# A change to a kernel

A Trainium2 kernel in raw Bass. Each change is traced through the code before it is run; then its result is given, and at the end why.

## The inputs

From the reference program:

~~~python
D_MODEL = 1024
BATCH = 1
SEQ = 512
DEPTH = 1
D_MIX = D_MODEL
D_S5 = D_MIX // 2
S5_GROUP = 16
N_S5_GROUPS = D_S5 // S5_GROUP
S5_STATE = 64
D_GDN = D_MIX - D_S5
GDN_HEAD_DIM = 128
N_GDN_HEADS = D_GDN // GDN_HEAD_DIM
CONV_WIDTH = 4
CHUNK = 64
D_IN = D_S5 + 4 * D_GDN + 2 * N_GDN_HEADS
N_EXPERT_GROUPS = 4
EXPERTS_PER_GROUP = 8
N_EXPERTS = N_EXPERT_GROUPS * EXPERTS_PER_GROUP
TOP_K_IN_GROUP = 2
D_EXPERT = D_MODEL // 4
N_MOD = 6
EPS = 1e-6
POOL_WIDTH = D_MODEL // 2
POOL_GROUPS = 4
POOL_GROUP_DIM = POOL_WIDTH // POOL_GROUPS
POOL_WINDOWS = (2, 4, 8, 16)
LRU_WIDTH = D_MODEL
LRU_HEADS = 16
LRU_HEAD_DIM = LRU_WIDTH // LRU_HEADS
RG_C = 8.0
IN_COLS = POOL_WIDTH + 2 * LRU_WIDTH + 2 * D_MODEL
N_GROUPS = 4
EXP_PER_GROUP = 4
N_EXP = N_GROUPS * EXP_PER_GROUP
TOP_K = 2
D_EXPERT_2 = D_MODEL // 2
_drawn_inputs = setup_inputs
def setup_inputs(seed=0):
    out = dict(first_inputs(seed))
    for name, value in second_inputs(seed + 1).items():
        if name != "x":
            out[name + "_2"] = value
    return out
def setup_inputs(seed=0):
    import zlib
    import numpy as np
    out = dict(_drawn_inputs(seed))
    spreads = {}
    factors = {'norm1_g': 4.548,
     'norm2_g': 3.514,
     'lam_re': 200.0,
     'lam_im': 3.611,
     'log_step': 3.437,
     's5_b_re': 6.56,
     's5_b_im': 21.31,
     's5_c_re': 4.607,
     's5_c_im': 21.588,
     'w_glu': 4.769,
     'b_glu': 55.818,
     'gdn_norm_g': 5.109,
     'norm1_g_2': 3.65,
     'pool_scale_2': 4.949,
     'conv_b_2': 2.999,
     'rg_b_r_2': 32.185,
     'rg_b_i_2': 8.0,
     'norm2_g_2': 2.743,
     'router_group_b_2': 5.149,
     'router_expert_b_2': 24.968,
     'norm_f_g_2': 22.9}
    for name, (base, spread) in spreads.items():
        noise = np.random.default_rng([zlib.crc32(name.encode()), seed]).standard_normal(out[name].shape)
        drawn = base * np.exp(spread * noise) if base else spread * noise
        out[name] = jnp.asarray(drawn.astype(out[name].dtype))
    for name, factor in factors.items():
        out[name] = (out[name] * factor).astype(out[name].dtype)
    return out
~~~

## The kernel

This version passes the check below. Parts that the changes do not touch are left out, as marked.

~~~python
from contextlib import ExitStack
import concourse.bass as bass
from concourse import mybir
F32 = mybir.dt.float32
I32 = mybir.dt.int32
U32 = mybir.dt.uint32
ALU = mybir.AluOpType
ACT = mybir.ActivationFunctionType
AX = mybir.AxisListType
P = 128
T = 512
NT = T // P
D = 1024
KD = D // P
HALF = 512
# ... lines 16 to 18 left out
CH = 64
NH = 4
# ... lines 21 to 34 left out
LATE = [9, 10, 11, 12, 14, 15, 16, 17]
# ... lines 36 to 69 left out
        self.steps, self.last, self.ups, self.downs = [], [], [], []
# ... lines 71 to 75 left out
        self.last = [0] * len(self.units)
# ... lines 77 to 150 left out
class Stream:
    def __init__(self, m, src):
        self.m, self.src, self.stop = m, src, len(src)
    def load(self, sp, lo, hi):
        for n in range(lo, min(hi, self.stop)):
            s, dst = n % RING, self.m.ring[:, n % RING, :]
            if self.src[n] is None:
                continue
            if n >= RING:
                sp.wait_ge(self.m.w_free[s], self.frees(n - RING))
            src = self.src[n]
            if n in LATE:
                sp.dma_start(dst.rearrange("p (c n) -> p c n", c=4), src).then_inc(self.m.w_ready[s], 16)
            else:
                sp.dma_start(dst[:, 0:src.shape[1]], src).then_inc(self.m.w_ready[s], 16)
# ... lines 166 to 178 left out
def as_columns(dve, st, out, spare, row, ident):
    by_chunk = spare.rearrange("p (k n) -> p k n", k=KD)
    st.link(dve.tensor_tensor(by_chunk, row.rearrange("p (k n) -> p k n", k=KD), rows_of(ident[:], KD), ALU.mult))
    st.link(dve.tensor_reduce(out, by_chunk, AX.X, ALU.add))
def token_mixer(nc, m, d, s5, g):
    with ExitStack() as ctx:
# ... lines 185 to 187 left out
        ps = m.mix_ps
        to_row, back, states, y_ps = ps[:, 4:8, :], ps[:, 4, :], ps[:, 5:7, :], ps[:, 7, :]
        mm, copied, term, conv, sil = (sem(n) for n in ("mm", "copied", "term", "conv", "sil"))
# ... lines 191 to 196 left out
        h4 = lambda ap: ap.rearrange("p (h n) -> p h n", h=NH)
        by_tile = lambda ap, n: ap.rearrange("p (t h n) -> p t h n", t=NT, h=NH)
        free, state = s5.c_pow[:].rearrange("p i r c -> p (i r c)"), s5.x[:]
        qk, cm, vn = by_tile(free[:, 0:1024], CH), free[:, 1024:2048].rearrange("p (b n) -> p b n", b=4), \
            free[:, 1024:2048].rearrange("p (b n) -> p b n", b=2)
        decay = free[:, 1024:1536].rearrange("p (b n) -> p b n", b=2)
        w_t = by_tile(s5.x[:].rearrange("p r n -> p (r n)"), CH)
# ... lines 204 to 206 left out
        xx = sin_at.rearrange("p (t x h n) -> p t x h n", t=NT, x=2, h=NH)
# ... lines 208 to 212 left out
        both = m.qkv[:, 0:8, :].rearrange("p k n -> p (k n)").rearrange("p (h t n) -> p h t n", h=NH, t=NT)
# ... lines 214 to 231 left out
        cmr, cx, w_ev, upd, done, zs = (sem(n) for n in ("cmr", "cx", "wev", "upd", "done", "zs"))
# ... lines 233 to 259 left out
        folded, squared, inverse, rooted, scaled, columns, scale_in, turned, a_out, a_done = \
            (sem(f"n1_{n}") for n in ("folded", "sq", "inv", "root", "scaled", "cols", "scale", "tr", "out", "done"))
# ... lines 262 to 276 left out
        t1, t2, t4, s1 = (quarter(first_slot[:, n * D:(n + 1) * D]) for n in range(4))
# ... lines 278 to 285 left out
        def multiplied(eng, q, what):
            if what == "p4":
                m.stream.wait_used(eng, IN0 + q)
            else:
                eng.wait_ge(mm, 9 + 6 * (q - 3) + ("p1", "p2", "p5", "p6", "p3", "p7").index(what) + 1)
        def added_up(eng, q, what):
            eng.wait_ge(x_out, 8 + 7 * (q - 3) + ("c11", "u2", "u4", "c12", "u3", "c22", "c21").index(what) + 1)
        def moved_out(eng, q, what):
            eng.wait_ge(rows, 4 + ((3, "p1"), (4, "p1"), (4, "p5")).index((q, what)) + 1)
        def summed(eng, q, what):
            names = [(3, n) for n in ("t1", "s1", "t2", "s2", "s4", "t4", "s3", "t3")] + [(4, n) for n in ("s1", "s2", "s4", "s3")]
            eng.wait_ge(perm_own, 16 + names.index((q, what)) + 1)
        with nc.Block() as block:
            @block.sync
            def _(sp):
                sp.dma_start(m.par[:, 0:KD], d["cols"][:, 0:KD]).then_inc(c_in, 16)
                sp.dma_start(m.par[:, KD:], d["cols"][:, KD:]).then_inc(par, 16)
                sp.dma_start(m.x[:], d["x"]).then_inc(m.x_in, 16)
                m.stream.load(sp, ADA0, IN0 + RING)
                sp.wait_ge(m.x_in, 16)
# ... lines 306 to 314 stand in the diff
                for c in (2, 3, 0, 1):
                    sp.dma_start(d["mod_rows"][1:2, c * HALF:(c + 1) * HALF], late_rows[1][32 * c:32 * c + 1, :]).then_inc(rows_st, 16)
                sp.wait_ge(rows_st, 64)
                sp.wait_ge(scale2_r, 2)
                sp.dma_start(m.mods[:, 3 * D:4 * D], d["mod_rows"][1, D:2 * D].partition_broadcast(P)).then_inc(shift_in, 16)
# ... lines 320 to 324 left out
            def _(pool):
# ... lines 326 to 329 left out
                st.link(pool.memset(m.ident[:], 0.0))
                pool.affine_select(out=m.ident[:], in_=m.ident[:], compare_op=ALU.not_equal, fill=1.0, base=0,
# ... lines 332 to 359 left out
                for r in range(4):
                    rows = slice(32 * r, 32 * r + 32)
                    for j in range(4):
                        to = s5.perm[rows, j, :].rearrange("p (g j h) -> p g j h", g=2, j=4)[:, :, j, :]
                        pool.tensor_copy(to, m.ident[rows, 32 * r:32 * r + 32].rearrange("p (g h) -> p g h", g=2))\
# ... lines 365 to 381 left out
                pool.tensor_tensor(t1, b_of[0, 1], b_of[0, 0], ALU.subtract).then_inc(perm_own, 1)
                pool.tensor_tensor(*v_sums["s1"]).then_inc(perm_own, 1)
                summed(pool, 3, "t1")
                pool.tensor_tensor(t2, b_of[1, 1], t1, ALU.subtract).then_inc(perm_own, 1)
# ... lines 386 to 395 left out
                multiplied(pool, 3, "p5")
                pool.tensor_tensor(*z_sums["s1"]).then_inc(perm_own, 1)
                multiplied(pool, 3, "p6")
                summed(pool, 4, "s1")
                pool.tensor_tensor(*z_sums["s2"]).then_inc(perm_own, 1)
                multiplied(pool, 3, "p3")
# ... lines 402 to 417 left out
            def _(dve):
# ... lines 419 to 451 left out
                def convolve(n):
# ... lines 453 to 457 left out
                    stt(o[:, 3:], z[:, :T - 3], w(0), o[:, 3:], ALU.mult, ALU.add).then_inc(conv, 1)
# ... lines 459 to 463 left out
                of_row = m.ident[:].rearrange("p (g j h) -> p j g h", g=2, j=4)
                st.link(dve.tensor_reduce(sel[:, 0, :], of_row, AX.XY, ALU.add))
                st.link(dve.tensor_reduce(sel[:, 1, :], m.ident[:].rearrange("p (r c) -> p r c", r=4), AX.X, ALU.add))
# ... lines 467 to 553 left out
                st.link(dve.tensor_reduce(s5.fold8[:], m.ident[:].rearrange("p (a e) -> p e a", a=4)[:, 0:8, :], AX.X, ALU.add))
# ... lines 555 to 581 left out
                st.link(tt(eye2, m.ident[:, 0:CH], m.ident[:, CH:P], ALU.add))
# ... lines 583 to 594 left out
                st.link(dve.tensor_copy(s5.of_time.rearrange("p j (g h) -> p j g h", g=2),
                                        m.ident[:].rearrange("p (g j h) -> p j g h", g=2, j=4)))
# ... lines 597 to 599 left out
                tt(eye_c, m.ident[:, 0:CH], m.ident[:, CH:P], ALU.add).then_inc(lvc, 1)
                for r in range(2):
                    st.link(dve.memset(pairs(s5.x[:, r, :])[:, :, 0], 0.0))
                def c11(q):
                    (to, moved), _ = ([r[:, :, h] for h in half_t] for r in rows_at[q])
                    moved_out(dve, q, "p1")
                    multiplied(dve, q, "p2")
                    tt(to, moved, both_p(1), ALU.add).then_inc(x_out, 1)
                def u2(q):
                    (_, moved), (to, _) = ([r[:, :, h] for h in half_t] for r in rows_at[q])
                    multiplied(dve, q, "p6")
# ... lines 611 to 620 left out
                def c12(q):
# ... lines 622 to 625 left out
                def u3(q):
# ... lines 627 to 633 left out
                def c21(q):
# ... lines 635 to 654 left out
                def lower(t):
# ... lines 656 to 663 left out
                    tt(xx[:, t, 1], rows_of(eye_c, NH), xx[:, t, 1], ALU.subtract).then_inc(x1, 1)
                    dve.wait_ge(egr, t + 1)
                    q = both[:, :, t, CH:3 * CH]
                    tt(q, q, h4(eg[:, t % 2, :]), ALU.mult).then_inc(qd, 1)
                def mask(i):
# ... lines 669 to 671 left out
                    tt(h4(cm[:, i % 4, :]), lt[:, t], rows_of(lvl(lv), NH), ALU.mult).then_inc(cmr, 1)
                def update(i):
# ... lines 674 to 676 left out
                    if lv < 5:
                        both = xx[:, t].rearrange("p x h n -> p (x h n)")
                        tt(both, both, b, ALU.subtract).then_inc(done, 1)
                    else:
                        tt(xx[:, t, 1], xx[:, t, 1], h4(b[:, 256:512]), ALU.subtract).then_inc(done, 1)
                        dve.wait_ge(done, i + 1)
                        c = slice(4 * t, 4 * t + 4)
                        st.link(tt(xx[:, t, 0], xx[:, t, 1], over(BETA[:, c], CH), ALU.mult))
                        tt(xx[:, t, 1], xx[:, t, 1], over(BG[:, c], CH), ALU.mult).then_inc(xs, 1)
# ... lines 686 to 699 left out
                def gate(t):
                    dve.wait_ge(o_tr, t + 1)
                    dve.wait_ge(zs, 4)
                    for a in range(2):
                        col = slice(t * P + CH * a, t * P + CH * a + CH)
                        stt(m.y_t[:, 4:8, col], h4(ps[:, 7, :])[:, :, CH * (1 - a):CH * (2 - a)], at(m.par, "gdn_g"), m.z_t[:, :, col],
# ... lines 706 to 710 left out
                def late_out(h):
                    m.stream.wait_used(dve, LATE[4 * h + 3])
# ... lines 713 to 731 left out
                c12(3)
                convolve(8)
                u3(3)
# ... lines 735 to 739 left out
                c21(3)
# ... lines 741 to 754 left out
                c12(4)
# ... lines 756 to 762 left out
                u3(4)
                c22(4)
                c21(4)
# ... lines 766 to 770 left out
                for c in range(8):
# ... lines 772 to 776 left out
                    if c == 0:
                        dve.wait_ge(val_ev, 2)
                        dve.tensor_copy(h4(vn[s, 0, :]), val_of(0)[s]).then_inc(vn_r, 1)
                        dve.wait_ge(so, 1)
                        dve.tensor_copy(state[:, 1, :], ps[:, 1, :]).then_inc(s_r, 1)
                    else:
                        dve.wait_ge(vp, c)
                        dve.wait_ge(val_ev, 2 * t + 2)
                        tt(h4(vn[s, c % 2, :]), val_of(t)[s], h4(ps[s, 2 + c % 2, :]), ALU.subtract).then_inc(vn_r, 1)
                    if 0 < c < 7:
                        dve.wait_ge(s_r, c)
                        st.link(tt(h4(state[:, (c + 1) % 2, :]), h4(state[:, c % 2, :]), over(g.gl[:, a, 4 * t:4 * t + 4], P), ALU.mult))
# ... lines 789 to 816 left out
                as_columns(dve, st, m.route_cols[:, 0, :], free[:, 0:D], m.mods[:, 4 * D:5 * D], m.ident)
                dve.wait_ge(shift_in, 16)
                as_columns(dve, st, m.route_cols[:, 1, :], free[:, 0:D], m.mods[:, 3 * D:4 * D], m.ident)
            @block.scalar
            def _(act):
                def channels_out(q):
                    product_of(act, q)
                    act.activation(m.u_t[:, q, :].rearrange("p (j n) -> p j n", j=4),
                                   ps[:, q, :].rearrange("p (n j) -> p j n", j=4), ACT.Copy).then_inc(copied, 1)
                def rows_out(q):
                    act.wait_ge(to_rows, 4)
                    act.activation(m.u_t[:, q, :].rearrange("p (i n) -> p i n", i=4), to_row[:, :, q * P:(q + 1) * P], ACT.Copy)\
                       .then_inc(rows, 1)
                def last_tap(n):
                    if n < 8:
                        product_of(act, 4 + n)
                    else:
                        added_up(act, 3, "c12" if n < 10 else "c21")
                    if 2 <= n < 10:
                        act.wait_ge(sil, n - 1)
                    act.activation(tap_sum(n), ps[:, n % 4, :] if n < 8 else v_rows[:, n - 8, :], ACT.Copy, scale=at(m.par, "conv_w")[:, 4 * n + 3:4 * n + 4])\
                       .then_inc(term, 1)
                def silu(n):
                    act.wait_ge(conv, n + 1)
# ... lines 841 to 845 left out
                def back_out(q):
                    act.wait_ge(to_ch, q + 1)
                    act.activation(m.u_t[:, q, :], back, ACT.Copy).then_inc(ch, 1)
# ... lines 849 to 852 left out
                def block_out(q, what):
                    bank, home, h = (0, 0, 1) if what == "p1" else (2, 1, 1)
                    multiplied(act, q, what)
                    act.activation(rows_at[q][home][:, :, half_t[h]], both_p(bank), ACT.Copy).then_inc(rows, 1)
# ... lines 857 to 862 left out
                def tokens_out(t):
                    act.wait_ge(vk, t + 1)
                    act.activation(v_tok[:, t, :], ps[:, 3, :], ACT.Copy).then_inc(vk_ev, 1)
                    act.activation(k_tok[:, t, :], ps[:, 7, :], ACT.Copy).then_inc(vk_ev, 1)
                    for h in range(NH):
                        n, c = slice(h * P, (h + 1) * P), 4 * t + h
                        act.activation(k_tail[:, t, n], ps[:, 7, n], ACT.Copy, scale=EKT[:, c:c + 1]).then_inc(vk_ev, 1)
                def values_out(t):
                    act.wait_ge(vals, t + 1)
                    b = 4 * min(t, 1)
                    act.activation(val_of(t), h4(ps[:, b, :]), ACT.Copy).then_inc(val_ev, 1)
                    act.activation(outer[:, :, t].rearrange("p h a c -> p a h c"),
                                   ps[:, b + 1:b + 3, 0:256].rearrange("p a (h c) -> p a h c", h=NH), ACT.Copy).then_inc(val_ev, 1)
# ... lines 876 to 887 left out
                own.link(act.activation(s5.half_pi[:], m.ones[:, 0:1], ACT.Copy, scale=TWO_PI / 4))
                def bin_copy(b):
                    act.wait_ge(bin_turned, b + 1)
                    act.activation(s5.b_in[:, 4 * b:4 * b + 4, :, :].rearrange("p i r s -> p (i r s)"), tp[:, b % 2, :], ACT.Copy)\
                       .then_inc(bin_out, 1)
                def scaled_in(t):
                    if t >= 2:
                        act.wait_ge(turned, 2 * t - 2)
                    act.activation(x_n[:, t % 2, :], m.x[:, t, :], ACT.Copy, scale=rstd[:, t:t + 1]).then_inc(scaled, 1)
                def turned_out(t):
                    for h in range(2):
                        act.wait_ge(turned, 2 * t + h + 1)
                        act.activation(m.a_t[:, 4 * h:4 * h + 4, t * P:(t + 1) * P],
                                       x_ps[:, h, :].rearrange("p (k n) -> p k n", k=4), ACT.Copy).then_inc(a_out, 1)
                def part_out(n):
# ... lines 903 to 905 left out
                    act.activation(part[:, n % 2, :], ps[:, n % 2, :], ACT.Copy).then_inc(ev, 1)
# ... lines 907 to 928 left out
                act.activation(partial, ps[:, 3, :], ACT.Copy).then_inc(gp, 1)
# ... lines 930 to 996 left out
                decays(0)
                decays(1)
                decays(2)
                decays(3)
# ... lines 1001 to 1015 stand in the diff
                    act.wait_ge(o_ev, 2 * t + 2)
                    for h in range(NH if t < NT - 1 else 2):
                        c = 4 * t + h
                        if c:
# ... lines 1020 to 1033 left out
                for c in range(8):
# ... lines 1035 to 1040 left out
                    if c:
# ... lines 1042 to 1044 left out
                        act.activation(o_tok[s, t % 2, :], ps[s, 2 + c % 2, :], ACT.Copy).then_inc(o_q, 1)
# ... lines 1046 to 1053 left out
            def _(pe):
                def bank_free(n):
                    if n >= 4:
                        pe.wait_ge(conv, n - 3)
# ... lines 1058 to 1081 left out
                def p1(q):
# ... lines 1083 to 1085 left out
                    else:
                        added_up(pe, 3, "c12")
                    block_product(0, block_of(q, 0, 0), b_of[0, 0]).then_inc(mm, 1)
                def p2(q):
                    if q == 3:
                        bank_free(9)
                    else:
                        added_up(pe, 3, "u3")
                    block_product(1, block_of(q, 0, 1), b_of[1, 0]).then_inc(mm, 1)
                def p5(q):
                    if q == 3:
                        bank_free(10)
                        summed(pe, 3, "t1")
# ... lines 1099 to 1101 left out
                    block_product(2, s1, t1).then_inc(mm, 1)
                def p6(q):
                    if q == 3:
                        bank_free(11)
                    else:
                        added_up(pe, 3, "c21")
                    summed(pe, q, "s2")
                    block_product(3, s2, t2).then_inc(mm, 1)
                def p3(q):
# ... lines 1111 to 1118 left out
                def p4(q):
                    added_up(pe, q, "u2" if q == 3 else "c12")
# ... lines 1121 to 1182 left out
                def spread(n):
# ... lines 1184 to 1187 left out
                    pe.matmul(ps[:, 4 + n % 4, :], m.ident[o, c:c + 1].to_broadcast([32, P]), length[o, :], start=True, stop=True)\
                      .then_inc(lens, 1)
                def score(t):
# ... lines 1191 to 1202 left out
                    for h in range(NH):
                        c = 4 * t + h
                        for s in half:
                            pe.matmul(ps[s, bb, h * CH:h * CH + CH], BETA[s, c:c + 1].to_broadcast([CH, CH]), m.ident[s, s],
# ... lines 1207 to 1213 left out
                def turn_x(t):
                    pe.wait_ge(x1, 4)
                    pe.wait_ge(egr, 4)
                    for h in range(NH):
                        for s in half:
                            last = pe.matmul(ps[s, (4, 7, 5, 6)[t], h * CH:h * CH + CH], xx[s, t, 1, h, :], m.ident[s, s],
                                             start=True, stop=True)
                    last.then_inc(xi_ps, 1)
                def first(i):
                    lv, t = steps[i]
                    pe.wait_ge(cmr, i + 1)
                    if i >= 3:
# ... lines 1226 to 1238 stand in the diff
                    pe.wait_ge(w_ev, i + 1)
                    if i >= 3:
                        pe.wait_ge(done, i - 2)
                    for h in range(NH):
                        n, n2 = slice(h * CH, h * CH + CH), slice(256 + h * CH, 256 + h * CH + CH)
                        for s in half:
                            if lv < 5:
                                pe.matmul(ps[s, 4 + i % 3, n], xx[s, t, 1, h, :], w_t[s, t, h, :], start=True, stop=True)
                        for s in half:
                            last = pe.matmul(ps[s, 4 + i % 3, n2], w_t[s, t, h, :], xx[s, t, 1, h, :], start=True, stop=True)
                    last.then_inc(upd, 1)
                def turn_tokens(t):
# ... lines 1251 to 1253 left out
                    for h in range(NH):
                        n = slice(h * P, (h + 1) * P)
                        pe.transpose(ps[:, 3, n], m.qkv[:, 8 + h, t * P:(t + 1) * P], m.ident[:])
                        for a in range(2):
                            last = pe.matmul(ps[half[a], 7, n], both[:, h, t, 192 * a:192 * a + CH], m.ident[:], start=True, stop=True)
                    last.then_inc(vk, 1)
                def values(t):
                    pe.wait_ge(xs, t + 1)
                    pe.wait_ge(vk_ev, 24)
                    if t == 0:
                        pe.wait_ge(w_ev, 20)
                    elif t == 1:
                        pe.wait_ge(done, 20)
# ... lines 1267 to 1269 left out
                    for h in range(NH):
                        n = slice(h * P, (h + 1) * P)
                        for s in half:
                            pe.matmul(ps[s, b, n], xx[s, t, 0, h, :], v_tok[s, t, n], start=True, stop=True)
                    for h in range(NH):
                        n = slice(h * P, (h + 1) * P)
                        for a, s in enumerate(half):
                            last = pe.matmul(ps[:, b + 1 + a, h * CH:h * CH + CH], k_tok[s, t, n], xx[s, t, 1, h, :], start=True, stop=True)
# ... lines 1278 to 1319 left out
                def turn_out(t):
# ... lines 1321 to 1325 left out
                    for h in range(NH):
                        n = slice(h * P, (h + 1) * P)
                        last = pe.transpose(ps[:, 7, n], o_tok[:, t % 2, n], m.ident[:])
# ... lines 1329 to 1339 left out
                def columns_of(n):
# ... lines 1341 to 1345 left out
                    if n == 3:
                        pe.matmul(ps[:, 3, 16:24], g_cols, m.ident[0:KD, 0:KD], start=True, stop=True).then_inc(columns, 1)
# ... lines 1348 to 1353 left out
                def turn_bin(b):
# ... lines 1355 to 1358 left out
                    for i in range(4 * b, 4 * b + 4):
                        for r in range(2):
                            for g in range(2):
                                s, o = slice(CH * g, CH * g + CH), CH * (2 * (i % 4) + r)
                                last = pe.matmul(tp[s, b % 2, o:o + CH], bin_t[s, i, r, :], m.ident[s, s], start=True, stop=True)
# ... lines 1364 to 1373 left out
                def turn(t):
                    pe.wait_ge(scaled, t + 1)
                    for h in range(2):
                        if t:
                            pe.wait_ge(a_out, 2 * t - 1 + h)
                        for k in range(4):
                            c = 4 * h + k
                            last = pe.transpose(x_ps[:, h, k * P:(k + 1) * P], x_n[:, t % 2, c * P:(c + 1) * P], m.ident[:])
                        last.then_inc(turned, 1)
                def modulation(n):
# ... lines 1384 to 1390 left out
                    for a4 in range(4):
                        g, cols = slice(32 * a4, 32 * a4 + 32), slice(a4 * P, (a4 + 1) * P)
                        last = pe.matmul(ps[g, n % 2, cols], m.ident[0:NADA, n:n + 1].to_broadcast([NADA, 32]), b_rows[:, cols],
                                         start=False, stop=True)
                    m.stream.free(last, ADA0 + n)
                def late_part(i):
                    h, j = i // 4, i % 4
                    m.stream.wait(pe, LATE[i])
# ... lines 1399 to 1402 left out
                    w = m.ring[:, LATE[i] % RING, :].rearrange("p (c k n) -> p c k n", c=4, k=2)
# ... lines 1404 to 1408 left out
                    m.stream.free(last, LATE[i])
                def warm_up(n):
                    pe.wait_ge(const, 2)
                    pe.wait_ge(par, 16)
                    for _ in range(n):
                        pe.matmul(ps[:, 2, :], m.ident[:], m.par[:, KD:KD + HALF], start=True, stop=True)
                def unread(*widths):
                    for n in widths:
                        pe.matmul(ps[:, 2, 0:n], m.ident[:], m.x[:, 0, 0:n], start=True, stop=True)
# ... lines 1418 to 1488 left out
                p3(3)
# ... lines 1490 to 1503 left out
                p3(4)
# ... lines 1505 to 1580 left out
def mix_and_route(nc, m, c, chunk0, gate, scale, shift, g_src, mixer, ctx, x):
# ... lines 1582 to 1585 left out
    ps = x.ps
# ... lines 1587 to 1607 left out
    slots, both, oh = sb("slots", [P, NT, NE]), sb("both", [P, NT, NE]), sb("oh", [P, NT, 2, NE])
# ... lines 1609 to 1634 left out
    eye = m.ident[0:NE, 0:NE]
# ... lines 1636 to 1647 left out
    def sync(sp):
        if g_src is not None:
            sp.dma_start(scale, g_src.partition_broadcast(P)).then_inc(g_in, 16)
            m.stream.load(sp, OUT20 + 1, NCHUNK)
# ... lines 1652 to 1676 left out
    def tensor(pe):
# ... lines 1678 to 1695 left out
        def turn_x(t):
            for h in range(2):
# ... lines 1698 to 1700 left out
                for k in range(4):
                    o = (4 * h + k) * P
                    last = pe.transpose(ps[:, 2 + h, k * P:(k + 1) * P], m.x[:, t, o:o + P], m.ident[:])
# ... lines 1704 to 1715 left out
        def turn_logits(t):
            pe.wait_ge(lg_out, t + 1)
            pe.transpose(ps[:, 5, t * NL:(t + 1) * NL], flat_t[:], m.ident[0:NL, 0:NL]).then_inc(logit, 1)
# ... lines 1719 to 1725 left out
        def keep_clock(bank, *widths):
            for n in widths:
                pe.matmul(ps[:, bank, 0:n], m.ident[:], m.x[:, 0, 0:n], start=True, stop=True)
# ... lines 1729 to 1752 left out
        if shift is not None:
            pe.wait_ge(shift_r, 1)
            pe.matmul(ps[:, 6, 320:320 + NL], shift_col[:].to_broadcast([NL, P]), m.ident[0:NL, 0:NL], start=True, stop=True)\
# ... lines 1756 to 1768 left out
        keep_clock(1, HALF)
# ... lines 1770 to 1794 left out
    def scalar(act):
# ... lines 1796 to 1800 left out
        if gate is not None:
            act.activation(m.gate2, m.mods[:, 5 * D:6 * D], ACT.Copy).then_inc(kept, 1)
        for t in range(NT):
# ... lines 1804 to 1808 left out
            act.activation(m.y_t[:, 0:4, t * P:(t + 1) * P], ps[:, 2, :].rearrange("p (k n) -> p k n", k=4), ACT.Copy)\
# ... lines 1810 to 1815 left out
            act.activation(flat_t[:], ps[0:NL, 4, 0:P], ACT.Copy).then_inc(lg_out, 1)
# ... lines 1817 to 1820 left out
        act.activation(rk[:], pr, ACT.Copy).then_inc(rk_r, 1)
        act.wait_ge(rows_in[2], 16)
        for h in range(2):
            act.wait_ge((half, x.tr)[h], 1)
            act.activation(x.xt[:, 4 * h:4 * h + 4, :], ps[:, h, :].rearrange("p (k n) -> p k n", k=4), ACT.Copy)\
# ... lines 1826 to 1829 left out
    def vector(dve):
# ... lines 1831 to 1865 left out
        def top_two(t):
# ... lines 1867 to 1878 left out
            st.link(stt(e, oh[:, t, 0, :], -3 * FAR_OFF, e, ALU.mult, ALU.add))
            st.link(red(of(V2), e, AX.X, ALU.max))
            first_of(e, of(V2), of(I2), spare, NE)
            st.link(ts(oh[:, t, 1, :], iot_m[:, 0:NE], of(I2), None, ALU.is_equal))
            if t < NT - 1:
                late_of(t)
            tt(both[:, t, :], oh[:, t, 0, :], oh[:, t, 1, :], ALU.add).then_inc(both_r, 1)
        def first_places(t0, t1):
            dve.wait_ge(rank, t1)
            for i, e in enumerate(first):
                st.link(ts(nth[:, i, t0:t1], pr[:, t0:t1, e], float(c.base[e]), None, ALU.add))
            for t in range(t0, t1):
                for i, e in enumerate(first):
                    s = slice(c.base[e], c.base[e] + c.cap[e])
                    ts(of_first[:, t, s], c.row_of[:, s], nth[:, i, t:t + 1], both[:, t, e:e + 1], ALU.is_equal, ALU.mult).then_inc(first_hot, 1)
        def late_of(t):
            of = lambda ap: ap[:, t:t + 1]
            st.link(ts(gex[:, t, :], lg[:, t, 0:NG], of(GMAX), None, ALU.subtract))
# ... lines 1897 to 1900 left out
        if shift is None:
            as_columns(dve, st, cols[:, 0, :], a[0], scale, m.ident)
# ... lines 1903 to 1907 left out
            dve.wait_ge(shift_ps, 1)
            dve.tensor_copy(shift_col[:], ps[0:NL, 4, 256:257]).then_inc(shift_r, 1)
            tt(w_lg, w_lg, over(cols[:, 0, :], NL), ALU.mult).then_inc(w_r, 1)
        add_product(0)
# ... lines 1912 to 1918 stand in the diff
                dve.wait_ge(shift_rows, 1)
                st.link(dve.tensor_copy(crow, ps[:, 6, 320:320 + NL]))
            if t < NT - 1:
                turned(t)
                add_product(2 * t + 2)
# ... lines 1924 to 1929 stand in the diff
        st.link(red(KEY, hit[:], AX.X, ALU.add))
        st.link(ts(hit[:, F:NE], key[:, F:NE], KEY, None, ALU.is_gt))
        st.link(red(RANK, hit[:, F:NE], AX.X, ALU.add))
        dve.wait_ge(both_r, NT)
        first_places(NT - 1, NT)
        st.link(ts(pick[:, F:NE], iot[0:NE, 0:NR], RANK, ranked[:], ALU.is_equal, ALU.mult))
        st.link(tt(prod[:], where[:], rows_of(pick[:], 2), ALU.mult))
        st.link(red(val[:, 0:2], prod[:], AX.X, ALU.add))
        st.link(stt(CNT, KEY, 1.0, e_col[:], ALU.mult, ALU.add))
        st.link(stt(OVER, CNT, 1.0 / 64, CAP, ALU.mult, ALU.subtract))
        st.link(ts(prod[:, 0, 0:4], steps4[:], OVER, None, ALU.is_lt))
# ... lines 1941 to 1991 left out
def experts(nc, m, c, tail_of, ctx, x):
# ... lines 1993 to 1999 left out
    hs, h, ht, ps, tr, xa, xd = x.hs, x.h, x.ht, x.ps, x.tr, x.xa, x.xd
# ... lines 2001 to 2066 left out
    def tensor(pe):
        def turn(i):
# ... lines 2069 to 2071 left out
            for k in range(KD):
                last = pe.transpose(ps[:, k // 4, (k % 4) * P:(k % 4 + 1) * P], xg[:, i % 2, k * P:(k + 1) * P], m.ident[:])
# ... lines 2074 to 2087 left out
        def turn_h(j):
            pe.wait_ge(hr, j + 1)
            for k in range(2):
                last = pe.transpose(ps[:, 4, k * P:(k + 1) * P], h[:, k * P:(k + 1) * P], m.ident[:])
# ... lines 2092 to 2111 left out
        for j in range(NJ):
# ... lines 2113 to 2123 left out
            turn_h(j)
            if j % 3 == 0 and 1 <= j // 3 <= L:
                pe.wait_ge(picked, j // 3)
                if j > 3:
                    pe.wait_ge(x.pick_in, j // 3 - 1)
# ... lines 2129 to 2134 stand in the diff
    def scalar(act):
        def x_in(i):
            act.wait_ge(tr, i + 1)
            act.activation(xt[:, 0:4, :], ps[:, 0, :].rearrange("p (k n) -> p k n", k=4), ACT.Copy).then_inc(xa, 1)
        def silu(j):
# ... lines 2140 to 2143 left out
        def h_t(j):
            act.wait_ge(htr, j + 1)
            act.activation(ht[:].rearrange("p k n -> p (k n)"), ps[:, 4, 0:256], ACT.Copy).then_inc(hte, 1)
        def y_out(j):
# ... lines 2148 to 2151 left out
            act.activation(out_at(i)[:, 0:HALF], ps[:, 6, :], ACT.Copy).then_inc(ya, 1)
        for j in range(NJ):
# ... lines 2154 to 2162 left out
            if j % 3 == 1 and 1 <= j // 3 <= L:
                act.wait_ge(pick_ps, j // 3)
                act.activation(x.pick[:, j // 3 - 1, :], ps[:, 5, :], ACT.Copy).then_inc(x.pick_in, 1)
        if c.gate is None:
            y_out(NJ - 1)
            act.activation(out_at(NP - 1)[:, HALF:D], ps[:, 7, :], ACT.Copy).then_inc(yd, 1)
# ... lines 2169 to 2242 left out
def overflow(nc, m, c, x, ctx):
# ... lines 2244 to 2248 left out
    xg, ysb, xt, hs, h, ht, ps = m.units[:, 2, 0:D], m.units[:, 2, D:2 * D], x.xt, x.hs, x.h, x.ht, x.ps
# ... lines 2250 to 2257 left out
    def tiles(eng, body, before, behind=None):
# ... lines 2259 to 2314 left out
    def tensor(pe):
# ... lines 2316 to 2322 left out
        def body(i):
            pe.wait_ge(got, i * 16 + 16)
            for k in range(KD):
                last = pe.transpose(ps[:, k // 4, (k % 4) * P:(k % 4 + 1) * P], xg[:, k * P:(k + 1) * P], m.ident[:])
            last.then_inc(tr, 1)
            pe.wait_ge(xe, i * 2 + 2)
            for v in range(HV):
# ... lines 2330 to 2335 left out
                for k in range(2):
                    last = pe.transpose(ps[:, 4, k * P:(k + 1) * P], h[:, k * P:(k + 1) * P], m.ident[:])
# ... lines 2338 to 2346 left out
    def scalar(act):
# ... lines 2348 to 2352 left out
        def body(i):
            act.wait_ge(tr, i + 1)
            for q in range(2):
                act.activation(xt[:, 4 * q:4 * q + 4, :], ps[:, q, :].rearrange("p (k n) -> p k n", k=4), ACT.Copy)\
                   .then_inc(xe, 1)
            for v in range(HV):
# ... lines 2359 to 2361 left out
                act.activation(ht[:].rearrange("p k n -> p (k n)"), ps[:, 4, 0:256], ACT.Copy).then_inc(hte, 1)
            if c.gate is None:
                act.wait_ge(down, i * HV + HV)
                for q in range(2):
                    act.activation(ysb[:, q * HALF:(q + 1) * HALF], ps[:, 6 + q, :], ACT.Copy).then_inc(ye, 1)
# ... lines 2367 to 2433 left out
def combine_and_store(nc, m, c, x, ctx, d):
# ... lines 2435 to 2440 left out
    g_in, done, own, sq, inv, root, scaled, fin_a, fin_v, stored, most, last = \
        (sem(n) for n in ("g", "done", "own", "sq", "inv", "root", "z", "fina", "finv", "stored", "most", "last"))
# ... lines 2443 to 2459 left out
    def scalar(act):
        for t in range(NT):
            for q in range(2):
                act.wait_ge(done, 2 * t + q + 1)
# ... lines 2464 to 2470 left out
            act.activation(y[t][:, 1, halves[0]], y[t][:, 0, halves[0]], ACT.Copy, scale=ms[:, t:t + 1]).then_inc(fin_a, 1)
# ... lines 2472 to 2477 left out
    def vector(dve):
        st = chain
        stt, ts, tt = dve.scalar_tensor_tensor, dve.tensor_scalar, dve.tensor_tensor
        def scale(t, q):
            if t == 0:
                dve.wait_ge(g_in, 16)
            dve.wait_ge(done, 2 * t + q + 1)
# ... lines 2485 to 2496 left out
        for t in range(NT):
            for q in range(2):
                add_half(dve, m, x, t, q, last, most, done)
# ... lines 2500 to 2526 left out
def combine_and_project(nc, m, c, x, ctx, d, s):
# ... lines 2528 to 2530 left out
    pz, ps = x.ps[:, 0:4, :], x.ps[:, 4:8, :]
# ... lines 2532 to 2547 left out
    own, pown, zeroed, dense_r, conv, gmm, ra, aa, sq, mu_r, mu_q, pin, pmm, pev, ca, cv, cnt_r, xdone = \
        (sem(n) for n in ("own", "pown", "zero", "dense", "conv", "gmm", "ra", "aa", "sq", "mur", "muq", "pin", "pmm",
# ... lines 2550 to 2562 left out
    def multiplied(eng, q, what):
        if what == "p4":
            m.stream.wait_used(eng, IN20 + q)
        else:
            eng.wait_ge(mm, MM0 + 6 * (q - 1) + ("p1", "p2", "p5", "p6", "p3", "p7").index(what) + 1)
    def added_up(eng, q, what):
        eng.wait_ge(ev_v, EV_V0 + 7 * (q - 1) + ("c11", "u2", "u4", "c12", "u3", "c22", "c21").index(what) + 1)
# ... lines 2570 to 2609 left out
    def sync(sp):
# ... lines 2611 to 2613 left out
        m.stream.load(sp, IN20, IN20 + 1)
        sp.dma_start(m.big[:, 12288:13312], d["heads"]).then_inc(m.heads_in, 16)
        sp.dma_start(m.big[:, 13312:13824], d["pool_w"]).then_inc(m.heads_in, 16)
        m.stream.load(sp, IN20 + 3, IN20 + 4)
        sp.wait_ge(tr, 2)
        sp.wait_ge(fin, 2)
        m.stream.load(sp, IN20 + 1, IN20 + 2)
        sp.wait_ge(a_ready, NT)
        m.stream.load(sp, IN20 + 2, IN20 + 3)
        m.stream.load(sp, IN20 + 4, OUT20 + 1)
    def tensor(pe):
        def turn(t):
            pe.wait_ge(a_ready, t + 1)
            for k in range(KD):
                last = pe.transpose(x.ps[:, 2 * t + k // 4, (k % 4) * P:(k % 4 + 1) * P], y[t][:, 1, k * P:(k + 1) * P], m.ident[:])
# ... lines 2629 to 2635 left out
        def keep_clock(n, to):
            for _ in range(n):
                pe.matmul(to, m.ident[:], m.gate2[:, 0:HALF], start=True, stop=True)
        def gates_of(q):
            pe.wait_ge(dense_r, 4 * q + 4)
            pe.wait_ge(conv, q + 1)
# ... lines 2642 to 2658 left out
        def seven(q):
# ... lines 2660 to 2662 left out
            if q > 1:
                added_up(pe, q - 1, "c12")
# ... lines 2665 to 2667 left out
            if q > 1:
                added_up(pe, q - 1, "u3")
# ... lines 2670 to 2681 left out
            if q > 1:
                added_up(pe, q - 1, "c21")
# ... lines 2684 to 2703 left out
        keep_clock(3, pz[:, 0, :])
# ... lines 2705 to 2719 left out
                m.stream.free(last, IN20)
            else:
                last.then_inc(mm, 1)
        for q in range(1, NIN2):
# ... lines 2724 to 2730 stand in the diff
            act.wait_ge(added, 2 * t + 2)
            if t:
                act.wait_ge(sq_z, t)
            act.activation(junk, m.x[:, t, :], ACT.Square, accum_out=ss[:, t // 2, t % 2:t % 2 + 1]).then_inc(sq_x, 1)
# ... lines 2735 to 2741 left out
        def turned(t):
            act.wait_ge(tr, t + 1)
            for h in range(2):
                act.activation(m.a_t[:, 4 * h:4 * h + 4, t * P:(t + 1) * P], x.ps[:, 2 * t + h, :].rearrange("p (k n) -> p k n", k=4),
                               ACT.Copy).then_inc(ev, 1)
        def first_norm(t):
            act.wait_ge(root, t // 2 + 1)
            act.activation(m.x[:, t, :], y[t][:, 0, :], ACT.Copy, scale=ms[:, t // 2, t % 2:t % 2 + 1]).then_inc(fin, 1)
# ... lines 2750 to 2762 left out
        act.activation(spare[:], m.ident[:, 0:1], ACT.Sqrt)
# ... lines 2764 to 2786 left out
        def gelu(q, what, row):
            added_up(act, q, {"top": "c12", "low": "c21"}[what])
            act.activation(row, row, ACT.Gelu_apprx_tanh).then_inc(ev_a, 1)
        def pooled(g):
            act.wait_ge(pmm, g + 1)
            act.activation(s.pool_y[:, g, :], ps[:, g % 2, :], ACT.Copy, scale=at(m.par, "pool_scale")[:, g:g + 1])\
# ... lines 2793 to 2796 left out
        for q in range(1, NIN2):
# ... lines 2798 to 2800 left out
            multiplied(act, q, "p1")
            act.activation(top[:, :, half_t[1]], both_p(0), ACT.Copy).then_inc(ev_a, 1)
# ... lines 2803 to 2811 left out
            else:
# ... lines 2813 to 2817 left out
                added_up(act, q, "c12")
                act.activation(top, top, ACT.Sigmoid).then_inc(ev_a, 1)
                if q < NIN2 - 1:
                    added_up(act, q, "c21")
                    act.activation(low, low, ACT.Sigmoid).then_inc(ev_a, 1)
                else:
                    for what, h in (("c22", half_t[1]), ("c21", half_t[0])):
                        added_up(act, q, what)
                        act.activation(low[:, :, h], low[:, :, h], ACT.Sigmoid).then_inc(ev_a, 1)
    def gpsimd(pool):
# ... lines 2828 to 2854 left out
        def average(g):
            w = 2 << g
            added_up(pool, 4, ("c12", "c21")[g // 2])
# ... lines 2858 to 2894 left out
    def vector(dve):
# ... lines 2896 to 2957 left out
        def taps_of(n, late):
            o, q = xc[:, n % 2, :], s.lru[:, n, :]
            w = lambda k: taps[:, 4 * n + k:4 * n + k + 1]
            if late:
                st.link(stt(o[:, 2:], q[:, :T - 2], w(1), o[:, 2:], ALU.mult, ALU.add))
                stt(o[:, 3:], q[:, :T - 3], w(0), o[:, 3:], ALU.mult, ALU.add).then_inc(conv, 1)
# ... lines 2964 to 2983 left out
        for q in range(1, NIN2):
# ... lines 2985 to 2988 left out
            (c11, c12), (c21, c22) = ([rows[:, :, h] for h in half_t] for rows in rows_at[q])
            moved_out(dve, q, "p1")
            multiplied(dve, q, "p2")
            tt(c11, c12, both_p(1), ALU.add).then_inc(ev_v, 1)
            multiplied(dve, q, "p6")
            tt(c21, c12, both_p(3), ALU.add).then_inc(ev_v, 1)
            multiplied(dve, q, "p5")
            added_up(dve, q, "u2")
            tt(c12, c21, both_p(2), ALU.add).then_inc(ev_v, 1)
            if q < GATES2:
                lru_tail(2 * q - 2)
            multiplied(dve, q, "p3")
            added_up(dve, q, "u4")
            tt(c12, c12, both_p(0), ALU.add).then_inc(ev_v, 1)
            if q < 4:
                heads_in(2 * q)
                added_up(dve, q, "c12")
                taps_of(2 * q, False)
            multiplied(dve, q, "p7")
            tt(c21, c21, both_p(1), ALU.add).then_inc(ev_v, 1)
            added_up(dve, q, "u3")
            tt(c22, c21, both_p(2), ALU.add).then_inc(ev_v, 1)
            if q < 4:
                taps_of(2 * q, True)
            multiplied(dve, q, "p4")
            added_up(dve, q, "c22")
            tt(c21, c21, both_p(3), ALU.add).then_inc(ev_v, 1)
            if q < GATES2:
                lru_tail(2 * q - 1)
            if q < 4:
                heads_in(2 * q + 1)
                added_up(dve, q, "c21")
# ... lines 3021 to 3026 left out
class Merge:
    def __init__(self, m, c, s, sem, ps, a0, a1):
        self.m, self.s, self.ps = m, s, ps
        self.mm, self.added, self.moved, self.weights, self.done, self.own = \
            (sem(f"mg{n}") for n in ("mm", "add", "out", "sum", "done", "own"))
# ... lines 3032 to 3058 left out
    def multiplied(self, eng, w, u, what):
        if (w, u, what) in self.events:
            eng.wait_ge(self.mm, self.events.index((w, u, what)) + 1)
        else:
            self.m.stream.wait_used(eng, self.chunk(w, u))
    def added_up(self, eng, w, u, what):
        eng.wait_ge(self.added, self.adds.index((w, u, what)) + 1)
# ... lines 3066 to 3069 left out
    def rows_done(self, eng, t, k):
        eng.wait_ge(self.done, 3 * (k // 4) + 1 + (k % 4) // 2 * (1 + t // 2))
# ... lines 3072 to 3104 left out
        last = self.part(pe, w, u, 3, self.block(w, u, 1, 1), t[4])
# ... lines 3106 to 3118 left out
    def scalar(self, act):
        for w, u in self.moves:
            self.multiplied(act, w, u, "p1")
            if (w, u) == ("a", 1):
                act.wait_ge(self.done, 3)
            act.activation(self.sums[w, u][0][:, :, self.n2], self.bank(w, 0).rearrange("p (b t) -> p b t", b=2), ACT.Copy).then_inc(self.moved, 1)
# ... lines 3125 to 3142 left out
    def vector(self, dve):
# ... lines 3144 to 3154 left out
        def gated(w, u, r, n):
            rows = self.sums[w, u][r][:, :, n]
            st.link(tt(rows, rows, self.gates[w][2 * u + r][:, :, n], ALU.mult))
            if w == "b":
                tt(rows, rows, self.sums["a", u][r][:, :, n], ALU.add).then_inc(self.done, 1)
# ... lines 3160 to 3210 left out
        x.ps = m.mix_ps if gate is not None else ctx.enter_context(nc.psum_tensor(f"{c.tag}_ps", [P, 8, HALF], F32))
# ... lines 3212 to 3256 left out
        m.ident, m.ones, m.tri = sb("ident", [P, P]), sb("ones", [P, P]), sb("tri", [P, P])
# ... lines 3258 to 3279 left out
        m.stream = Stream(m, src)
# ... lines 3281 to 3322 left out
                m.mix_ps = m.both_stages.enter_context(nc.psum_tensor("mix_ps", [P, 8, HALF], F32))
# ... lines 3324 to 3383 left out
~~~

## The check

Each version is built for the chip and then run in the instruction-level simulator with its race detector on. The run must end, and the outputs must be finite and agree with the reference within bounds. A version can fail by a data race, a semaphore race, a deadlock, NaN or inf, wrong values, a read of memory that it has not written, or a refusal by the build. The simulator fills memory that was never written with NaN and refuses most reads of bytes that still belong to an earlier tile. The race detector takes semaphore waits and drains, with what follows from them, as order. Queue order serves between TensorE's matmuls and transposes, except in the row-tile case below; on another engine it does not order a compute instruction's write after an earlier compute instruction's read, whatever the distance. It also counts as data races, when nothing orders them, two engines on one PSUM bank and 32-partition quadrant, reads included; two matmuls from different row tiles of one tiling mode into one bank and quadrant; and two Pool instructions in which different Q7 cores both read or both write the same 16 partitions, the cores being counted from each operand's start partition. A wait on an engine's compute instruction covers its earlier compute instructions. Most reads of SBUF or PSUM bytes last written under another tensor's name are refused, padding included.

## Change 1, to the kernel above

~~~diff
--- before.py
+++ after.py
@@ -306,9 +306,14 @@
                 for k in range(2):
                     sp.dma_start(d["y_rows"][k * T:(k + 1) * T].rearrange("(t p) n -> p t n", p=P), m.x[:]).then_inc(finite, 16)
                 m.stream.load(sp, IN0 + RING, LATE[0])
+                m.stream.load(sp, LATE[2], LATE[2] + 1)
+                multiplied(sp, 4, "p3")
+                sp.wait_ge(conv, 12)
+                m.stream.load(sp, LATE[1], LATE[1] + 1)
                 m.stream.wait_used(sp, IN0 + 4)
-                sp.wait_ge(conv, 12)
-                m.stream.load(sp, LATE[0], LATE[7])
+                sp.wait_ge(done, 16)
+                m.stream.load(sp, LATE[0], LATE[0] + 1)
+                m.stream.load(sp, LATE[3], LATE[7])
                 m.stream.load(sp, OUT0, OUT0 + 2)
                 m.stream.load(sp, LATE[7], LATE[7] + 1)
                 sp.wait_ge(mod_ev, 2)
@@ -1001,15 +1006,15 @@
                 for t in range(NT):
                     act.wait_ge(xi_ps, t + 1)
                     act.activation(xx[:, t, 0], h4(ps[:, (4, 7, 5, 6)[t], 0:256]), ACT.Copy).then_inc(xi_ev, 1)
-                added_up(act, 4, "c21")
                 for i, (lv, t) in enumerate(steps):
                     act.wait_ge(cx, i + 1)
                     if lv > 1:
                         act.wait_ge(upd, i - 3)
-                    act.activation(w_t[:, t], h4(ps[:, i % 3, 0:256]), ACT.Copy).then_inc(w_ev, 1)
+                    act.activation(w_t[:, t], h4(ps[:, 2 - i % 3, 0:256]), ACT.Copy).then_inc(w_ev, 1)
                     if i in (4, 8, 12, 16):
                         tokens_out(i // 4 - 1)
                     if i in (6, 10, 14, 18):
+                        added_up(act, 4, "c21")
                         z = m.z_t[:, i // 4 - 1, :]
                         act.activation(z, z, ACT.Silu).then_inc(zs, 1)
                 def square(t):
@@ -1226,13 +1231,13 @@
                         pe.wait_ge(w_ev, i - 2)
                     else:
                         pe.wait_ge(xi_ev, 4)
-                        added_up(pe, 4, "c21")
+                        added_up(pe, 4, ("c12", "u3", "c21")[i])
                     if lv > 1:
                         pe.wait_ge(done, i - 3)
                     for h in range(NH):
                         n = slice(h * CH, h * CH + CH)
                         for s in half:
-                            last = pe.matmul(ps[s, i % 3, n], cm[s, i % 4, n], xx[s, t, 0, h, :], start=True, stop=True)
+                            last = pe.matmul(ps[s, 2 - i % 3, n], cm[s, i % 4, n], xx[s, t, 0, h, :], start=True, stop=True)
                     last.then_inc(cx, 1)
                 def second(i):
                     lv, t = steps[i]
@@ -1912,7 +1917,7 @@
         add_product(1)
         for t in range(NT):
             if t == NT - 1:
-                first_places(0, NT - 1)
+                first_places(0, NT - 2)
                 turned(t)
             normed(t)
             if t == 0 and shift is not None:
@@ -1924,6 +1929,8 @@
             top_two(t)
             if t < NT - 1:
                 add_product(2 * t + 3)
+            else:
+                first_places(NT - 2, NT - 1)
         dve.wait_ge(count, NT)
         st.link(stt(key[:], pc, 64.0, iot[0:NE, 0:NE], ALU.mult, ALU.subtract))
         st.link(tt(hit[:], key[:], eye, ALU.mult))
@@ -2129,6 +2136,7 @@
                 for t in range(NT):
                     last = pe.transpose(ps[:, 5, t * P:(t + 1) * P], by_token[:, t, :], m.ident[:])
                 last.then_inc(pick_ps, 1)
+        pe.matmul(ps[:, 2, 0:HALF // 2], m.ident[:], m.x[:, 0, 0:HALF // 2], start=True, stop=True)
         down(NJ - 1)
         rest.tensor(pe)
         tail.tensor(pe)
@@ -2724,7 +2732,7 @@
             if q in (6, 7):
                 pooled(2 * q - 12)
             seven(q)
-        keep_clock(1, ps[:, 2, :])
+        keep_clock(2, ps[:, 2, :])
     def scalar(act):
         st = Steps(act, sq)
         def squares_x(t):
~~~

### Trace

1. The hunks in order.
 - Sync: `LATE` = [9,10,11,12,14,15,16,17]. One `load(9,17)` becomes 11, then 10 (after `mm` for p3(4) and `conv` 12), then 9 (after `IN0 + 4` used and `done` 16), then 12..16.
 - Scalar: the c21 wait moves from before the `steps` loop to trips 6, 10, 14, 18. The bank read becomes `2 - i % 3`.
 - Tensor `first`: the bank becomes `2 - i % 3`, and the wait for i = 0, 1, 2 becomes c12, u3, c21.
 - Routing vector: `first_places(0, 3)` becomes `(0, 2)` before tile 3 and `(2, 3)` after `top_two(3)`.
 - Experts tensor: one 256-column matmul into bank 2 before `down(NJ - 1)`.
 - Projection tensor: `keep_clock(2, ...)` for `keep_clock(1, ...)`.

2. Sync coverage: 11, 10, 9 and `range(12, 17)` give the same set as `range(9, 17)`, index 13 included. Each load keeps `wait_ge(self.m.w_free[s], self.frees(n - RING))`. `multiplied(sp, 4, "p3")` asks for 9 + 6 + 4 + 1 = 20, below the last count 21 (p7), so it can be met.

3. Does `done` 16 hang? `update(i)` increments `done` once per step, and `values` waits for `done` 20, so 16 is reachable if no earlier instruction needs chunk 9 or 12..16. Calls of `late_part` and `late_out` stand in left-out lines, as do `RING` and some users of the ring slots as scratch. Nothing printed shows a cycle or an overwritten operand.

4. `first` for i = 0 writes bank 2 after c12(4), that is `x_out` 8 + 7 + 4 = 19. Who still reads bank 2? p5 is there: `block_product(2, s1, t1)`. c22 needs p5 and comes after u3. For q = 4 however `moved_out` lists `(4, "p5")`, and `block_out` copies bank 2 to the row half with home 1, h 1, so an SBUF copy exists for c22(4). The other user of p5, u4, precedes c12 in the order "c11","u2","u4","c12". The ScalarE copy of p5 precedes the `xi_ev` increments on ScalarE, and PE has `pe.wait_ge(xi_ev, 4)`. The body of c22(4) is left out; the printed lines agree with bank 2 being free.

5. i = 1 writes bank 1 after u3. Bank 1 holds p2 (read by c11) and, in the sister code, p7 (read by u3), so the wait fits. i = 2 writes bank 0 after c21. `p4` for q = 4 waits for c12, which fits p4 reusing bank 0 once c12 has read p3 there; c21 then reads it. The three waits match the three banks.
 For i = 3, bank 2 is reused after `w_ev` 1; for i = 19 bank 1 after `w_ev` 17. Producer and consumer use the same expression. `values(0)` waits for `w_ev` 20, so all banks 0 to 2 are evacuated.

6. May ScalarE write `w_t` (in `s5.x`) and Silu `z_t` without the early c21 wait? Trip 0 waits for `cx` 1, which is behind PE's own earlier products. The z rows are touched first at i = 6, where the c21 wait now stands; `cx` 7 already implied it through `first(2)`. The wait was needed by z and stays ahead of it. No cycle: of PE's work c21(4) needs nothing later than p4(4), queued on PE before `first(0)`, as the old `first(0)` needed c21 too.

7. Routing, with NT = 4. `first_places(t0, t1)` does `dve.wait_ge(rank, t1)` and then reads `pr[:, t0:t1, e]`. What is `pr`? ScalarE evacuates it whole with `act.activation(rk[:], pr, ACT.Copy)` into an SBUF copy, and `rank` counts its production per tile. It is the PSUM result of the rank matmuls, holding all tiles in one small [P, NT, NE] region (64 columns). Its declaration is left out. With other banks taken for transposes, logits and shift rows, one bank for the four tiles is what the use indicates.

8. Before the change, the reads ran in two moments.
 - `first_places(0, 3)` waited for `rank` 3, with `both_r` at 3. The matmul for tile 3 depends on `both[:, 3]`, written by `top_two(3)`, later on the same VectorE queue. PE could not write `pr` during those reads.
 - `first_places(3, 4)` waited for `rank` 4, the last.
 So no rank matmul was ever pending while VectorE read `pr`.

9. After the change, trip t = 3 opens with `first_places(0, 2)`. `top_two(0..2)` have already run, so `both_r` is 3 and PE may do rank for tile 2, whose inputs are ready. VectorE waits only for `rank` 2. The two `ts(nth[:, i, 0:2], pr[:, 0:2, e], ...)` streams and the tile 2 matmul have no order shown between them. Could rank for tile 2 be held back until after the reads? The old `first_places(0, 3)` needed it before anything later on VectorE, so PE holds it behind no event that follows on VectorE. Only a wait inside `add_product(7)` for a later PE event could order it first; that body is not printed.

10. The second moment is tighter. `top_two(3)` ends with `tt(both[:, t, :], ...).then_inc(both_r, 1)`, making `both_r` 4. The next instruction is `first_places(2, 3)`, which waits for `rank` 3 and reads `pr[:, 2:3, e]`. Rank for tile 3 is now released and writes `pr`'s bank on all partitions, while VectorE reads another column of it. The wait that would exclude this is `rank` 4, and it comes only at `first_places(3, 4)`. Disjoint columns do not help: the Trainium skill's PSUM page says two engines in one bank and quadrant collide whatever the address. The rank matmul's own waits are left out; a wait on `first_hot` there could close this place, but not the one in step 9.

11. Other effects of that hunk: `first_hot` still rises in order t = 0, 1, 2, 3 with the same total, and the `nth` slices are disjoint. No value changes by order.

12. The added experts matmul: bank 2 is written after `turn_h(NJ - 1)`, which waits for `hr` NJ, so the last hidden tile has been formed from the up-products. Operands `m.ident` and `m.x` are initialised float32 SBUF, and 256 columns fit one bank. The extra `keep_clock` trip repeats an existing write on the same queue; PE order covers the pair.

13. Weighing: the bank reversal and its three waits hold together, and the sync reordering shows no fault in print. The split of `first_places` removes the property that all released rank matmuls had finished before VectorE read `pr`. The forecast is a PSUM bank conflict between a rank matmul and VectorE's read of `pr`, reported as a data race. The doubt lies in the left-out placement of `pr` and PE's waits.

Verdict before the run: it fails with a data race (chance of passing: 27 in 100).

### Result

The version failed with a data race.

~~~text
PsumBankConflict: PSUM bank conflict (core 0): DVE READ(mix_ps) and the earlier PE WRITE(mix_ps) both use PSUM bank 7, partitions 0-31, and nothing orders them: the earlier instruction is PE instruction #1787 and engine DVE is only synchronized with PE instructions through #1783.
Prior Instruction I-5265 :  PE Matmult out=[dt.float32@mix_ps_set+3648:[[4096, 128], [1, 32]]] in=[dt.float32@m1r_both_set+64:[[128, 128], [1, 32]], dt.float32@tri_set:[[128, 128], [1, 128]]] start_tensor_calc=False stop_tensor_calc=True tile_size=(128, 128) tile_position=(0, 0)  update:S[m1r_rank]++1
Current Instruction I-7675 : DVE TensorScalarPtr wait:S[m1r_rank]>=2 out=[dt.float32@m1r_nth_set:[[8, 128], [1, 2]]] in=[dt.float32@mix_ps_set+3588:[[4096, 128], [32, 2]], 0] op0=AluOpType.add reverse0=False op1=AluOpType.bypass reverse1=False apply_transpose=False is_tensor_scalar_addr=False is_scalar_tensor_tensor=False is_tensor_tensor_scan=False negate_second_output=False  update:S[m1r_own]++1
~~~

## Why change 1 failed

Another version passed the same check. Against the failing version:

~~~diff
--- before.py
+++ after.py
@@ -1888,10 +1888,11 @@
             if t < NT - 1:
                 late_of(t)
             tt(both[:, t, :], oh[:, t, 0, :], oh[:, t, 1, :], ALU.add).then_inc(both_r, 1)
-        def first_places(t0, t1):
+        def places_in(t0, t1):
             dve.wait_ge(rank, t1)
             for i, e in enumerate(first):
                 st.link(ts(nth[:, i, t0:t1], pr[:, t0:t1, e], float(c.base[e]), None, ALU.add))
+        def first_places(t0, t1):
             for t in range(t0, t1):
                 for i, e in enumerate(first):
                     s = slice(c.base[e], c.base[e] + c.cap[e])
@@ -1917,6 +1918,7 @@
         add_product(1)
         for t in range(NT):
             if t == NT - 1:
+                places_in(0, NT - 1)
                 first_places(0, NT - 2)
                 turned(t)
             normed(t)
@@ -1938,6 +1940,7 @@
         st.link(ts(hit[:, F:NE], key[:, F:NE], KEY, None, ALU.is_gt))
         st.link(red(RANK, hit[:, F:NE], AX.X, ALU.add))
         dve.wait_ge(both_r, NT)
+        places_in(NT - 1, NT)
         first_places(NT - 1, NT)
         st.link(ts(pick[:, F:NE], iot[0:NE, 0:NR], RANK, ranked[:], ALU.is_equal, ALU.mult))
         st.link(tt(prod[:], where[:], rows_of(pick[:], 2), ALU.mult))
@@ -2136,7 +2139,8 @@
                 for t in range(NT):
                     last = pe.transpose(ps[:, 5, t * P:(t + 1) * P], by_token[:, t, :], m.ident[:])
                 last.then_inc(pick_ps, 1)
-        pe.matmul(ps[:, 2, 0:HALF // 2], m.ident[:], m.x[:, 0, 0:HALF // 2], start=True, stop=True)
+        for n in range(2):
+            pe.matmul(ps[:, 2, n * P:(n + 1) * P], m.ident[:], m.ident[:], start=True, stop=True)
         down(NJ - 1)
         rest.tensor(pe)
         tail.tensor(pe)
~~~

`first_places(0, NT - 2)` does `dve.wait_ge(rank, t1)` with t1 = 2, then reads `pr[:, t0:t1, e]`. The message shows that read at `mix_ps_set+3588`, two tiles 32 columns apart. The prior matmul I-5265 writes 32 columns at +3648. Bank 7 starts at 7 × 512 = 3584, so the write is columns 64 to 95, tile 2 of `pr`. It increments `m1r_rank`. VectorE waits only for 2 and is synchronized through PE instruction #1783, while the write is #1787.

In the passing kernel `first_places(0, NT - 1)` waited for `rank` 3, which covers tile 2; tile 3 needed `both[:, 3]`, which VectorE wrote later.

The repair's `places_in(0, NT - 1)` again waits for 3 before reading `pr`, and `places_in(NT - 1, NT)` waits for 4. The split-off `first_places` reads `c.row_of`, `nth` and `both`, and no longer `pr`. This restores the order, so it is a cure.

The rule stands in the message and the PSUM page: two engines in one bank and quadrant collide even at disjoint columns. By that page a chip raises `PSUM_COLLISION` and the read mostly returns wrong data if the two overlap in time.

The trace in hindsight. Step 9 decided it: wait for `rank` 2, tile 2's matmul unordered. It reached the true cause. Step 7 is false in "(64 columns)": the message gives 32 columns per tile, so four tiles make 128 here.

Step 7's bank for `pr`, and step 9's freedom of the tile 2 matmul, rested on left-out lines; the message settles both, with bank 7. Step 5 guessed p4's bank from its wait.

Step 10's second conflict, tile 3 against `pr[:, 2:3, e]`, is likely by the same rule but not run. The repaired version lacks it, since tile 2's column is read before `top_two(3)`.

The bank reversal, its waits and the sync reordering stand in the version that passed the check. The experts matmul of step 12 does not: the repair replaces it with two of 128 columns that read only `m.ident`, so these runs do not settle step 12's claim about `m.x`. That difference does not touch the read or the write in the message.

To carry over. When a call that reads PSUM is split and its wait count drops, list the matmuls already released above that count and check whether they write the same bank and quadrant, even at other columns.
